# A change to a kernel

A Trainium2 kernel in Tile. Each change is traced through the code before it is run; then its result is given, and at the end why.

## The inputs

From the reference program:

~~~python
D_MODEL = 1024
BATCH = 1
SEQ = 256
DEPTH = 2
HEAD_DIM = 64
Q_BLOCK = 128
ROPE_THETA = 10000.0
EPS = 1e-6
NSA_HEADS = 8
NSA_KV_GROUPS = 2
NSA_CMP_LEN = 32
NSA_CMP_STRIDE = 16
NSA_CMP_HIDDEN = 128
NSA_SEL_LEN = 64
NSA_SEL_TOPK = 16
NSA_WINDOW = 512
FORCE_SCORE = 1e9
NSA_WIDTH = NSA_HEADS * HEAD_DIM
NSA_KV_WIDTH = NSA_KV_GROUPS * HEAD_DIM
FOX_HEADS = 8
FOX_WIDTH = FOX_HEADS * HEAD_DIM
MEM_LEN = 256
MEM_HEADS = 4
MEM_HEAD_DIM = 128
MEM_WIDTH = MEM_HEADS * MEM_HEAD_DIM
N_BRANCH = 3
IN_SPLITS = (NSA_WIDTH, 6 * NSA_KV_WIDTH, 3 * NSA_HEADS, NSA_WIDTH,
             3 * FOX_WIDTH, FOX_HEADS, FOX_WIDTH,
             MEM_WIDTH, MEM_WIDTH,
             N_BRANCH * D_MODEL)
IN_WIDTH = sum(IN_SPLITS)
kernel_name = 'hybrid_nsa_fox_memory_block'
_drawn_inputs = setup_inputs
def setup_inputs(seed: int = 0) -> dict:
    key = jax.random.key(seed)
    ks = jax.random.split(key, 24)
    f32 = jnp.float32
    L = DEPTH
    def nrm(k, shape, scale):
        return jax.random.normal(k, shape, f32) * scale
    def gain(k, shape):
        return 1.0 + 0.05 * jax.random.normal(k, shape, f32)
    cmp_in = NSA_CMP_LEN * HEAD_DIM
    return {
        'x': nrm(ks[0], (BATCH, SEQ, D_MODEL), 1.0),
        'mem': nrm(ks[1], (BATCH, MEM_LEN, D_MODEL), 1.0),
        'norm_g': gain(ks[2], (L, D_MODEL)),
        'mem_norm_g': gain(ks[3], (L, D_MODEL)),
        'w_in': nrm(ks[4], (L, D_MODEL, IN_WIDTH), D_MODEL ** -0.5),
        'nsa_q_norm': gain(ks[5], (L, HEAD_DIM)),
        'nsa_k_norm': gain(ks[6], (L, 3, HEAD_DIM)),
        'cmp_pe_k': nrm(ks[7], (L, NSA_CMP_LEN, HEAD_DIM), 0.1),
        'cmp_w1_k': nrm(ks[8], (L, cmp_in, NSA_CMP_HIDDEN), cmp_in ** -0.5),
        'cmp_w2_k': nrm(ks[9], (L, NSA_CMP_HIDDEN, HEAD_DIM), NSA_CMP_HIDDEN ** -0.5),
        'cmp_pe_v': nrm(ks[10], (L, NSA_CMP_LEN, HEAD_DIM), 0.1),
        'cmp_w1_v': nrm(ks[11], (L, cmp_in, NSA_CMP_HIDDEN), cmp_in ** -0.5),
        'cmp_w2_v': nrm(ks[12], (L, NSA_CMP_HIDDEN, HEAD_DIM), NSA_CMP_HIDDEN ** -0.5),
        'fox_q_norm': gain(ks[13], (L, HEAD_DIM)),
        'fox_k_norm': gain(ks[14], (L, HEAD_DIM)),
        'fox_f_bias': jax.random.uniform(ks[15], (L, FOX_HEADS), f32, 1.0, 4.0),
        'mem_q_norm': gain(ks[16], (L, MEM_HEAD_DIM)),
        'mem_k_norm': gain(ks[17], (L, MEM_HEAD_DIM)),
        'w_mem_kv': nrm(ks[18], (L, D_MODEL, 2 * MEM_WIDTH), D_MODEL ** -0.5),
        'w_branch_a': nrm(ks[19], (L, NSA_WIDTH, D_MODEL), NSA_WIDTH ** -0.5),
        'w_branch_b': nrm(ks[20], (L, FOX_WIDTH, D_MODEL), FOX_WIDTH ** -0.5),
        'w_branch_m': nrm(ks[21], (L, MEM_WIDTH, D_MODEL), MEM_WIDTH ** -0.5),
        'w_out': nrm(ks[22], (L, D_MODEL, D_MODEL), D_MODEL ** -0.5),
    }
def setup_inputs(seed=0):
    import zlib
    import numpy as np
    out = dict(_drawn_inputs(seed))
    spreads = {}
    factors = {'norm_g': 3.022,
     'mem_norm_g': 8.0,
     'nsa_q_norm': 8.0,
     'nsa_k_norm': 8.0,
     'cmp_pe_k': 8.0,
     'cmp_pe_v': 4.378,
     'fox_q_norm': 8.0,
     'fox_k_norm': 8.0,
     'mem_q_norm': 8.0,
     'mem_k_norm': 8.0}
    for name, (base, spread) in spreads.items():
        noise = np.random.default_rng([zlib.crc32(name.encode()), seed]).standard_normal(out[name].shape)
        drawn = base * np.exp(spread * noise) if base else spread * noise
        out[name] = __import__('jax').numpy.asarray(drawn.astype(out[name].dtype))
    for name, factor in factors.items():
        out[name] = (out[name] * factor).astype(out[name].dtype)
    return out
~~~

## The kernel

This version passes the check below. Parts that the changes do not touch are left out, as marked.

~~~python
from contextlib import ExitStack
import numpy as np
import concourse.bass as bass
import concourse.tile as tile
from concourse import mybir
from concourse._compat import with_exitstack
F32 = mybir.dt.float32
F32R = mybir.dt.float32r
AF = mybir.ActivationFunctionType
ALU = mybir.AluOpType
AXX = mybir.AxisListType.X
D = 1024
T = 256
NT = 2
NEG = -1e30
EPS = 1e-6
C_Q, C_K1, C_K2, C_SA = 0, 512, 1024, 1304
C_FQ, C_FK, C_FV, C_F, C_SB = 1816, 2328, 2840, 3352, 3360
C_MQ, C_SM, C_MG = 3872, 4384, 4896
def shape_constants():
    half = 32
    inv = (10000.0 ** (-np.arange(half, dtype=np.float32) / np.float32(half))).astype(np.float32)
# ... lines 23 to 25 left out
    sin2 = np.concatenate([-sin, sin], 1).reshape(NT, 128, 64).transpose(1, 0, 2)
    ident = np.eye(128, dtype=np.float32)
    p = np.arange(128)
    ntri = -(p[:, None] <= p[None, :]).astype(np.float32)
# ... lines 30 to 35 left out
    cm = np.where(p[None, :] <= p[:, None], 0.0, NEG).astype(np.float32)
    parts = [ident, cos2, sin2, ntri, even, odd, cmask, bmask, cm]
    cst = np.concatenate([a.reshape(128, -1) for a in parts], 1).astype(np.float32)
    return np.ascontiguousarray(cst)
def bcast(ap, parts, offset, n):
    return bass.AP(tensor=ap.tensor, offset=ap.offset + offset, ap=[[0, parts], [1, n]])
@with_exitstack
def hybrid_kernel(ctx: ExitStack, tc, I, cst_d, out_d):
    nc = tc.nc
    sb = ctx.enter_context(tc.tile_pool(name="sb", bufs=1))
    ps = ctx.enter_context(tc.tile_pool(name="ps", bufs=1, space=bass.MemoryType.PSUM))
    def S(shape, tag, bufs=1, dt=F32):
        return sb.tile(shape, dt, tag=tag, name=tag, bufs=bufs)
    def bank(tag, bufs):
        return lambda: ps.tile([128, 512], F32, tag=tag, name=tag, bufs=bufs)
    pmm, pS, pT, pO = bank("mm", 4), bank("S", 1), bank("T", 2), bank("O", 1)
    def T2():
        return S([128, 520], "t2", bufs=5)
    def split_rows(w, c0, n):
        k = w.shape[0]
        return [[w[r:r + 256, c0:c0 + n]] for r in range(0, k, 256)]
    def stream():
        def mkv(l):
            return split_rows(I["w_mem_kv"][l], 0, 512) + split_rows(I["w_mem_kv"][l], 512, 512)
        out = mkv(0)
        for l in range(2):
            w = I["w_in"][l]
            out += split_rows(w, C_K1, 512)
            out += [a + b for a, b in zip(split_rows(w, C_K2, 280), split_rows(w, C_F, 8))]
            out += split_rows(w, C_Q, 512) + [a + ["grd"] for a in split_rows(w, C_SA, 512)]
            cw = [[I[f"cmp_w1_{nm}"][l][r:r + 1024, :]] for nm in ("k", "v") for r in (0, 1024)]
            for a, b in zip(split_rows(w, C_FK, 512), cw):
                out += [a, b]
            for c in (C_FQ, C_FV, C_MQ, C_SB, C_SM, C_MG, C_MG + 512):
                out += split_rows(w, c, 512)
            for i, nm in enumerate("abm"):
                if i:
                    out += split_rows(w, C_MG + i * D, 512) + split_rows(w, C_MG + i * D + 512, 512)
                for n in (0, 512):
                    wb = I[f"w_branch_{nm}"][l]
                    if i == 0:
                        out += [[wb[g * 256 + r:g * 256 + r + 128, n:n + 512] for g in range(2)] for r in (0, 128)]
                    else:
                        out += split_rows(wb, n, 512)
            o0, o1 = split_rows(I["w_out"][l], 0, 512), split_rows(I["w_out"][l], 512, 512)
            out += o0[:2] + o1[:2] + o0[2:] + o1[2:]
            if l == 0:
                out += mkv(1)
        return out
    W = stream()
    loaded, parts = [], []
    RAW, LEAD, WB = 3, 1, 2
    def load_w():
        if len(loaded) == len(W):
            return
        spec = [c for c in W[len(loaded)] if c != "grd"]
        raw = S([128, 1024], "wraw", bufs=RAW)
        if spec[0].shape[0] == 128:
            v, n = raw.rearrange("p (k f) -> p k f", k=2), 512
# ... lines 95 to 107 left out
    def split_w():
# ... lines 109 to 111 left out
        k = v.shape[1]
        wh = S([128, 1024], "whi", bufs=WB, dt=F32R).rearrange("p (k f) -> p k f", k=k)
        wl = S([128, 1024], "wlo", bufs=WB, dt=F32R).rearrange("p (k f) -> p k f", k=k)
        if "grd" in W[len(parts)]:
            for j in range(2):
# ... lines 117 to 126 left out
    def next_w():
        q = used[0]
        used[0] += 1
        while len(parts) < min(q + 1 + LEAD, len(W)):
            while len(loaded) < min(len(parts) + RAW, len(W)) and len(loaded) <= len(parts):
                load_w()
            split_w()
        return parts[q]
    clock = [0]
    conts, units, pipe = [], [], [None, None]
    def later(d, fn):
        conts.append((clock[0] + d, fn))
    def tick():
        clock[0] += 1
        t_, p_ = pipe
        pipe[1], pipe[0] = t_, None
        if t_:
            t_.transpose()
        if p_:
            p_.product()
        if units:
            u_ = units.pop(0)
            u_.scores()
            pipe[0] = u_
        due = [c for c in conts if c[0] <= clock[0]]
        conts[:] = [c for c in conts if c[0] > clock[0]]
        for _, fn in due:
            fn()
    done_ = set()
    def mark(k):
        done_.add(k)
    def need(k):
        for _ in range(60):
            if k in done_:
                return
            tick()
        raise AssertionError(k)
    def gemm_steps(act, pp, g, last, consume):
        hi, lo = act[:2]
        wh, wl, n = next_w()
        for t in range(NT):
            ts = slice(t * 128, (t + 1) * 128)
            o_ = pp[t][:, :n]
            for k in range(2):
                kg = g * 2 + k
                nc.tensor.matmul(o_, hi[:, kg, ts], wh[:, k, :n], start=(kg == 0), stop=False)
                nc.tensor.matmul(o_, lo[:, kg, ts], wh[:, k, :n], start=False, stop=False)
                nc.tensor.matmul(o_, hi[:, kg, ts], wl[:, k, :n], start=False, stop=last and k == 1)
            if last:
                consume(t, o_)
        tick()
    def gemm(act, kk, consume, between=None):
        pp = [pmm(), pmm()]
        for g in range(kk // 2):
            gemm_steps(act, pp, g, g == kk // 2 - 1, consume)
            if between:
                between(g)
    cst = S([128, cst_d.shape[1]], "cst")
    mrow0 = S([128, NT, D], "big")
    def gain_rows(ap, offset):
        h = [S([128, 512], tag, bufs=2) for tag in ("PTh", "PTl")]
        for i in range(2):
            nc.sync.dma_start(h[i], bcast(ap, 128, offset + i * 512, 512))
        return h
# ... lines 191 to 200 left out
    def take(n):
        off[0] += n
        return cst[:, off[0] - n:off[0]]
    ident = take(128)
# ... lines 205 to 216 left out
    def evac(dst, src):
        evq[0] += 1
        if evq[0] % 2:
            nc.scalar.activation(dst, src, AF.Copy)
        else:
            nc.vector.tensor_copy(dst, src)
    def b3(ap, nh, w):
        return ap[:, :, None].to_broadcast([ap.shape[0], nh, w])
    def heads(p, n):
        return p.rearrange("p (h d) -> p h d", h=n)
    def rstd_of(ss, width, tag, scale=1.0):
        n = ss.shape[1]
        r = S([128, n], tag, bufs=4)
        nc.gpsimd.tensor_scalar(r, ss, 1.0 / width, EPS, op0=ALU.mult, op1=ALU.add)
        nc.gpsimd.tensor_tensor(r, r, mhalf[:, 0:n], op=ALU.pow)
        if not isinstance(scale, float) or scale != 1.0:
            nc.gpsimd.tensor_scalar(r, r, scale, None, op0=ALU.mult)
        return r
    def ss_heads(src, nh, w, scale=1.0):
        sq = T2()[:, :nh * w]
        ss = S([128, 8], "ss", bufs=6)[:, :nh]
        nc.scalar.activation(sq, src, AF.Square, scale=scale)
        nc.vector.tensor_reduce(ss, heads(sq, nh), axis=AXX, op=ALU.add)
        return ss
    def split_evac(hi, lo, src, scale=1.0):
        nc.scalar.activation(hi, src, AF.Copy, scale=scale)
        if isinstance(scale, float) and scale == 1.0:
            nc.vector.tensor_tensor(lo, src, hi.bitcast(F32), op=ALU.subtract)
        else:
            nc.vector.scalar_tensor_tensor(lo, src, scale, hi.bitcast(F32), op0=ALU.mult, op1=ALU.subtract)
    def act_pair(kk, tag):
        return [S([128, kk * T], tag + hl, bufs=2, dt=F32R).rearrange("p (k t) -> p k t", k=kk) for hl in "hl"]
    def to_T(dst, src, t, k0, scale=1.0):
        hi, lo = dst[:2]
        q = pT()
        for k in range(4):
            nc.tensor.transpose(q[:, k * 128:(k + 1) * 128], src[:, k * 128:(k + 1) * 128], ident)
        ts = slice(t * 128, (t + 1) * 128)
        split_evac(hi[:, k0:k0 + 4, ts], lo[:, k0:k0 + 4, ts], q.rearrange("p (k t) -> p k t", k=4), scale)
    def rope(dst, src, nh, Ct, St):
        tmp = heads(T2()[:, :nh * 64], nh)
        nc.vector.tensor_tensor(dst, src, Ct, op=ALU.mult)
        nc.vector.tensor_tensor(tmp[:, :, 0:32], src[:, :, 32:64], St[:, :, 0:32], op=ALU.mult)
        nc.vector.tensor_tensor(tmp[:, :, 32:64], src[:, :, 0:32], St[:, :, 32:64], op=ALU.mult)
        nc.gpsimd.tensor_tensor(dst, dst, tmp, op=ALU.add)
    def tb(ap, nh):
        return ap[:, None, :].to_broadcast([128, nh, 64])
    def mem_load():
        mrow = S([128, NT, D], "big")
        gb = gain_rows(I["mem_norm_g"], D)
        nc.sync.dma_start(mrow, I["mem"][0].rearrange("(t p) d -> p t d", p=128))
        return mrow, gb
    def mem_norm(mrow, gb, spread):
        mT = act_pair(8, "aT")
        rm = []
        for t in range(NT):
            xn = S([128, D], "t4", bufs=2)
            for k0 in (0, 4):
                ks = slice(k0 * 128, k0 * 128 + 512)
                nc.vector.tensor_tensor(xn[:, ks], mrow[:, t, ks], gb[k0 // 4], op=ALU.mult)
                def f(xn=xn, t=t, k0=k0):
                    to_T(mT, xn[:, k0 * 128:k0 * 128 + 512], t, k0)
# ... lines 279 to 282 left out
        def stats():
            for t in range(NT):
                ss = S([128, 1], "ssx", bufs=4)
                for j in range(2):
                    s2 = S([128, 1], "ssx2", bufs=4)
                    nc.scalar.activation(T2()[:, :512], mrow[:, t, j * 512:(j + 1) * 512], AF.Square, accum_out=s2)
                    if j == 0:
                        s1 = s2
                nc.gpsimd.tensor_tensor(ss, s1, s2, op=ALU.add)
                rm.append(rstd_of(ss, D, "rm"))
            mark("mem")
        if spread:
            later(5, stats)
# ... lines 296 to 298 left out
    def mem_kv(l, mT, rm):
        KT = [S([128, 4, T], f"mK{i}", dt=F32R) for i in range(2)]
        V = [S([128, NT, 512], f"mV{i}", dt=F32R) for i in range(2)]
        def on_k(t, p):
            ss = ss_heads(p, 4, 128, scale=rm[t])
            r = rstd_of(ss, 128, "rmk", rm[t])
            def s1():
                kn = T2()[:, :512]
                nc.vector.tensor_tensor(heads(kn, 4), heads(p, 4), b3(r, 4, 128), op=ALU.mult)
                def s2():
                    q = pT()
                    for h in range(4):
                        nc.tensor.transpose(q[:, h * 128:(h + 1) * 128], kn[:, h * 128:(h + 1) * 128], ident)
                    ts = slice(t * 128, (t + 1) * 128)
                    split_evac(KT[0][:, :, ts], KT[1][:, :, ts], q.rearrange("p (h t) -> p h t", h=4))
                later(1 + t, s2)
            later(1, s1)
        def on_v(t, p):
            nc.scalar.activation(V[0][:, t], p, AF.Copy, scale=rm[t])
            nc.vector.scalar_tensor_tensor(V[1][:, t], p, rm[t], V[0][:, t].bitcast(F32), op0=ALU.mult, op1=ALU.subtract)
        gemm(mT, 8, on_k)
        gemm(mT, 8, on_v)
        return KT, V
    class Out:
        def __init__(self, n, done):
            self.left, self.done, self.O = n, done, None
        def add(self, cols, lhsT, rhs):
            first = self.O is None
            if first:
                self.O = pO()
            nc.tensor.matmul(self.O[0:lhsT.shape[1], cols], lhsT, rhs, start=first, stop=False, skip_group_check=True)
        def close(self):
            self.left -= 1
            if self.left == 0:
                self.done(self.O)
    class Unit:
        def __init__(self, score, groups, diag, gate, order, product):
            self.score, self.groups, self.diag, self.gate, self.order, self.prod = score, groups, diag, gate, order, product
        def scores(self):
            sp = pS()
            self.score(sp)
            if self.diag:
                v = self.diag(sp)
                nc.vector.tensor_tensor(v, v, cm[:, None, :].to_broadcast([128, v.shape[1], 128]), op=ALU.add)
            m = S([128, 4], "m", bufs=4)
            d = S([128, 4], "d", bufs=4)
            self.P = S([128, 512], "P", bufs=2)
            n = 0
            for o_, w, c in self.groups:
                nc.vector.tensor_reduce(m[:, n:n + c], heads(sp[:, o_:o_ + w * c], c), axis=AXX, op=ALU.max, negate=True)
                for i in range(c):
                    k = slice(o_ + i * w, o_ + (i + 1) * w)
                    nc.scalar.activation(self.P[:, k], sp[:, k], AF.Exp, bias=m[:, n:n + 1], accum_out=d[:, n:n + 1])
                    n += 1
            d = d[:, :n]
            nc.vector.reciprocal(d, d)
            if self.gate is not None:
                g = self.gate()
                dg = d if len(g.shape) == 2 else heads(d, g.shape[1])
                nc.vector.tensor_tensor(dg, dg, g, op=ALU.mult)
            n = 0
            for o_, w, c in self.groups:
                P3 = heads(self.P[:, o_:o_ + w * c], c)
                nc.gpsimd.tensor_tensor(P3, P3, b3(d[:, n:n + c], c, w), op=ALU.mult)
                n += c
        def transpose(self):
            q = pT()
            for i, b in enumerate(self.order):
                nc.tensor.transpose(q[:, i * 128:(i + 1) * 128], self.P[:, b * 128:(b + 1) * 128], ident)
            w = 128 * len(self.order)
            self.PT = [S([128, 512], tag, bufs=2, dt=F32R)[:, :w] for tag in ("PTh", "PTl")]
            split_evac(self.PT[0], self.PT[1], q[:, :w])
        def product(self):
            self.prod(*self.PT)
    def fold(dst, O, rows, cols=slice(0, 512)):
        tm = T2()[0:64, :cols.stop - cols.start]
        nc.scalar.activation(tm, O[64:128, cols], AF.Copy)
        nc.vector.tensor_tensor(dst[rows], O[0:64, cols], tm, op=ALU.add)
    kcT = [S([128, 2, 16], f"kcT{i}", dt=F32R) for i in range(2)]
    for z_ in kcT:
        nc.gpsimd.memset(z_.bitcast(F32), 0.0)
    mT, rm = mem_norm(mrow0, gb0, False)
    load_w()
    load_w()
    for t in range(NT):
        nc.sync.dma_start(x[t], I["x"][0, t * 128:(t + 1) * 128, :])
    nc.sync.dma_start(cst[:, 128:], cst_d[:, 128:])
    for l in range(2):
        sm = S([128, 264], "smallp")
        g4 = sm[:, 0:256].rearrange("p (a d) -> p a d", a=4)
        nc.sync.dma_start(sm[:, 0:64], bcast(I["nsa_q_norm"], 128, l * 64, 64))
        nc.sync.dma_start(sm[:, 64:256], bcast(I["nsa_k_norm"], 128, l * 192, 192))
        fbias = sm[:, 256:264]
        nc.sync.dma_start(fbias, bcast(I["fox_f_bias"], 128, l * 8, 8))
        gb = gain_rows(I["norm_g"], l * D)
        gcol = S([128, 4], "gcol")
        nc.gpsimd.memset(gcol, 1.0)
        col = lambda name: I[name][l:l + 1, :].rearrange("a p -> p a")
        nc.sync.dma_start(gcol[0:64, 0:1], col("fox_q_norm"))
        nc.sync.dma_start(gcol[0:64, 1:2], col("fox_k_norm"))
# ... lines 399 to 405 left out
        fg = S([128, 1], "fg")
        mg = S([128, 1], "mg")
        Ct = S([128, NT, 3, 64], "Ct")
        St = S([128, NT, 3, 64], "St")
        def tables():
            nc.gpsimd.memset(fg, 1.0)
            nc.gpsimd.tensor_tensor(fg[0:64], gcol[0:64, 0:1], gcol[0:64, 1:2], op=ALU.mult)
            nc.gpsimd.tensor_scalar(fg[0:64], fg[0:64], 0.125, None, op0=ALU.mult)
            nc.gpsimd.tensor_tensor(mg, gcol[:, 2:3], gcol[:, 3:4], op=ALU.mult)
            nc.gpsimd.tensor_scalar(mg, mg, 128.0 ** -0.5, None, op0=ALU.mult)
            for i, a in enumerate((0, 2, 3)):
                gv = g4[:, a, :]
                for t in range(NT):
                    nc.gpsimd.tensor_tensor(Ct[:, t, i, :], cos[:, t, :], gv, op=ALU.mult)
                    nc.gpsimd.tensor_tensor(St[:, t, i, 0:32], sin[:, t, 0:32], gv[:, 32:64], op=ALU.mult)
                    nc.gpsimd.tensor_tensor(St[:, t, i, 32:64], sin[:, t, 32:64], gv[:, 0:32], op=ALU.mult)
        later(2, tables)
        hT = act_pair(8, "aT")
        def norm_x():
            for t in range(NT):
                xn = S([128, D], "t4", bufs=2)
                ss = S([128, 1], "ssx", bufs=4)
                nc.scalar.activation(xn, x[t], AF.Square, accum_out=ss)
                r = rstd_of(ss, D, "rx")
                def f(t=t, xn=xn, r=r):
                    for k0 in (0, 4):
                        ks = slice(k0 * 128, k0 * 128 + 512)
                        nc.vector.scalar_tensor_tensor(xn[:, ks], x[t][:, ks], r, gb[k0 // 4],
                                                       op0=ALU.mult, op1=ALU.mult)
                        later(1 + k0 // 4 + t, lambda k0=k0: to_T(hT, xn[:, k0 * 128:k0 * 128 + 512], t, k0))
                later(1 + t, f)
            later(5, lambda: mark(("h", l)))
        later(1, norm_x)
        need("mem")
        mKT, mV = mem_kv(l, mT, rm)
        done_.discard("mem")
        need(("h", l))
        KH = S([128, 2, 2, T], "KH", dt=F32R)
        KL = S([128, 2, T], "KL", dt=F32R)
# ... lines 445 to 447 left out
        def rope_k(t, p, i):
            r = rstd_of(ss_heads(p, 2, 64), 64, "rk")
            kr = heads(T2()[:, :128], 2)
            rope(kr, heads(p, 2), 2, tb(Ct[:, t, i, :], 2), tb(St[:, t, i, :], 2))
            def s1():
                nc.vector.tensor_tensor(kr, kr, b3(r, 2, 64), op=ALU.mult)
                def s2():
                    q = pT()
                    nc.tensor.transpose(q[:, 0:128], kr.rearrange("p h d -> p (h d)"), ident)
                    ts = slice(t * 128, (t + 1) * 128)
                    for g in range(2):
                        gs, os_ = slice(g * 64, (g + 1) * 64), slice(64 - g * 64, 128 - g * 64)
                        nc.scalar.activation(KH[gs, g, i - 1, ts], q[gs, 0:128], AF.Copy)
                        nc.vector.tensor_copy(KH[os_, g, i - 1, ts], q[gs, 0:128])
                        nc.vector.tensor_tensor(KL[gs, i - 1, ts], q[gs, 0:128], KH[gs, g, i - 1, ts].bitcast(F32),
                                                op=ALU.subtract)
                later(1 + t, s2)
            later(1, s1)
        VN = S([128, 2, NT, 2, 128], "VN", dt=F32R)
        def put_v(t, p, br):
            hi, lo = VN[:, br, t, :, 0:64], VN[:, br, t, :, 64:128]
            nc.scalar.activation(hi, heads(p, 2), AF.Copy)
            nc.vector.tensor_tensor(lo, heads(p, 2), hi.bitcast(F32), op=ALU.subtract)
        def on_k1(t, p):
            nc.scalar.activation(kcr[:, t, 1], heads(p[:, 128:256], 2), AF.Copy)
            put_v(t, p[:, 384:512], 0)
            rope_k(t, p[:, 256:384], 1)
            rope(kcr[:, t, 0], heads(p[:, 0:128], 2), 2, tb(cos[:, t, :], 2), tb(sin[:, t, :], 2))
        def on_k2(t, p):
            put_v(t, p[:, 128:256], 1)
            nc.scalar.activation(gat[:, t], p[:, 256:280].rearrange("p (h c) -> p h c", c=3), AF.Tanh, scale=0.5)
            nc.vector.tensor_tensor(fz[:, t], p[:, 280:288], fbias, op=ALU.add)
            rope_k(t, p[:, 0:128], 2)
# ... lines 481 to 483 left out
        def compress_in(i):
# ... lines 485 to 490 left out
            L = T2()[:, :480].rearrange("p (c g n) -> p c g n", c=16, g=2)
# ... lines 492 to 496 left out
            L3 = L.rearrange("p c g n -> p c (g n)")
            def s1():
                nc.scalar.activation(Lhl[i][:, :, 0:30], L3, AF.Copy)
                nc.vector.tensor_tensor(Lhl[i][:, :, 30:60], L3, Lhl[i][:, :, 0:30].bitcast(F32), op=ALU.subtract)
# ... lines 501 to 505 left out
        def forget():
# ... lines 507 to 512 left out
            nc.scalar.activation(fe, fe, AF.Exp, scale=-1.0)
            def s1():
                nc.vector.tensor_scalar(fu, fe, 2.0, None, op0=ALU.add)
                nc.vector.reciprocal(fu, fu)
                nc.vector.tensor_tensor(fu, fu, fe, op=ALU.mult)
                nc.vector.tensor_tensor(fe, fu, fu, op=ALU.mult)
                nc.vector.tensor_scalar(fw, fe, 1.0 / 17, None, op0=ALU.mult)
                for k in (15, 13, 11, 9, 7, 5, 3):
                    nc.vector.scalar_tensor_tensor(fw, fw, 1.0 / k, fe, op0=ALU.add, op1=ALU.mult)
                nc.vector.scalar_tensor_tensor(fw, fw, 1.0, fu, op0=ALU.add, op1=ALU.mult)
                nc.vector.scalar_tensor_tensor(lf.rearrange("p t h -> p (t h)"), fw, -2.0, fm,
                                               op0=ALU.mult, op1=ALU.add)
            later(1, s1)
            def s2():
                cp = pT()
                nc.tensor.matmul(cp[:, 0:8], ntri, lf[:, 0, :], start=True, stop=True)
                nc.tensor.matmul(cp[:, 8:16], ntri, lf[:, 1, :], start=True, stop=False)
                nc.tensor.matmul(cp[:, 8:16], nones, lf[:, 0, :], start=False, stop=True)
                nc.vector.tensor_copy(ncs.rearrange("p t h -> p (t h)"), cp[:, 0:16])
            later(2, s2)
        later(1, forget)
        QA = S([128, 2, 4, T], "big", dt=F32R)
        def on_q(t, p):
            r = rstd_of(ss_heads(p, 8, 64), 64, "rq", scale=0.125)
            qr = heads(T2()[:, :512], 8)
            rope(qr, heads(p, 8), 8, tb(Ct[:, t, 0, :], 8), tb(St[:, t, 0, :], 8))
            def s1():
                qp = T2()[:, :512].rearrange("p (j g d) -> p j g d", j=4, g=2)
                for g in range(2):
                    nc.vector.tensor_tensor(qp[:, :, g, :], qr[:, g * 4:g * 4 + 4, :], b3(r[:, g * 4:g * 4 + 4], 4, 64),
                                            op=ALU.mult)
                def s2():
                    q = pT()
                    for j in range(4):
                        nc.tensor.transpose(q[:, j * 128:(j + 1) * 128], qp[:, j].rearrange("p g d -> p (g d)"), ident)
                    q = q.rearrange("p (j t) -> p j t", j=4)
                    ts = slice(t * 128, (t + 1) * 128)
                    for g in range(2):
                        gs, os_ = slice(g * 64, (g + 1) * 64), slice(64 - g * 64, 128 - g * 64)
                        nc.scalar.activation(QA[gs, g, :, ts], q[gs], AF.Copy)
                        nc.vector.tensor_tensor(QA[os_, g, :, ts], q[gs], QA[gs, g, :, ts].bitcast(F32),
                                                op=ALU.subtract)
                later(1 + t, s2)
            later(1, s1)
        gemm(hT, 8, on_q)
        def on_silu(dst):
            def f(_, p):
                th = T2()[:, :512]
                nc.scalar.activation(th, p, AF.Tanh, scale=0.5)
                nc.vector.scalar_tensor_tensor(dst(_), th, 1.0, p, op0=ALU.add, op1=ALU.mult)
            return f
        def silu_path_T():
            sg = S([128, 4, T], "sg", bufs=2)
            hi, lo = hT
            pp = [pmm(), pmm()]
            for q in range(4):
                wh, wl, _ = next_w()
                for j in range(4):
                    o_ = pp[j // 2][:, (j % 2) * 256:(j % 2 + 1) * 256]
                    for k in range(2):
                        kg = q * 2 + k
                        ch, cl = [w_[:, k, j * 128:(j + 1) * 128] for w_ in (wh, wl)]
                        nc.tensor.matmul(o_, ch, hi[:, kg, :], start=(kg == 0 and j % 2 == 0), stop=False,
                                         skip_group_check=True)
                        nc.tensor.matmul(o_, ch, lo[:, kg, :], start=False, stop=False, skip_group_check=True)
                        nc.tensor.matmul(o_, cl, hi[:, kg, :], start=False, stop=(kg == 7), skip_group_check=True)
                    if q == 3 and j % 2:
                        on_silu(lambda i: sg[:, 2 * i:2 * i + 2, :].rearrange("p j t -> p (j t)"))(j // 2, pp[j // 2])
                tick()
            return sg
        sgA = silu_path_T()
        Vc = S([128, 512], "Vc").rearrange("p (r g d) -> p r g d", r=4, g=2)
        def compress_out(i, hp):
            ch = S([60, 128], "cmph", bufs=2)
            nc.scalar.activation(ch, hp[0:60, 0:128], AF.Copy)
            def s1():
                q = pT()
                nc.tensor.transpose(q[:, 0:60], ch, ident[0:60, 0:60])
                hs = S([128, 30], "cmphs", bufs=2)
                nc.vector.tensor_reduce(hs, q[:, 0:60].rearrange("p (a n) -> p n a", a=2), axis=AXX, op=ALU.add)
                th = S([128, 30], "cmpth", bufs=2)
                nc.scalar.activation(th, hs, AF.Tanh, scale=0.5)
                def s2():
                    if i == 0:
                        sT = S([128, 30], "sT")
                        nc.vector.scalar_tensor_tensor(sT, th, 1.0, hs, op0=ALU.add, op1=ALU.mult)
                        later(1, lambda: key(sT))
                    else:
                        sT = S([128, 4, 2, 16], "sTv")
                        nc.gpsimd.memset(sT, 0.0)
                        nc.vector.scalar_tensor_tensor(hs, th, 1.0, hs, op0=ALU.add, op1=ALU.mult)
                        nc.vector.tensor_copy(sT[:, :, :, 0:15], heads(hs, 2)[:, None].to_broadcast([128, 4, 2, 15]))
                        later(1, lambda: value(sT))
                later(1, s2)
            def key(sT):
                kp = pT()
                nc.tensor.matmul(kp[0:30, 0:64], sT, w2[:, 0, :], start=True, stop=True)
                kk = S([30, 64], "ckk")
# ... lines 611 to 615 left out
                def s4():
# ... lines 617 to 619 left out
                    def s5():
                        q2 = pT()
                        nc.tensor.transpose(q2[:, 0:30], kn.rearrange("p g d -> p (g d)"), ident[0:30, 0:30])
                        nc.scalar.activation(kcT[0][:, :, 0:15], heads(q2[:, 0:30], 2), AF.Copy)
                        for g in range(2):
                            gs = slice(g * 64, (g + 1) * 64)
                            nc.vector.tensor_tensor(kcT[1][gs, g, 0:15], q2[gs, g * 15:g * 15 + 15],
                                                    kcT[0][gs, g, 0:15].bitcast(F32), op=ALU.subtract)
                    later(1, s5)
                later(1, s4)
            def value(sT):
                vp = pT()
                nc.tensor.matmul(vp[:, 0:64], sT.rearrange("p r g n -> p (r g n)"), w2[:, 1, :], start=True, stop=True)
                nc.vector.tensor_tensor(Vc.rearrange("p r g d -> p (r g) d"), vp[:, 0:64][:, None, :].to_broadcast([128, 8, 64]), b3(bmask, 8, 64),
                                        op=ALU.mult)
            later(1, s1)
        cbox = []
        def compress_step(j):
# ... lines 638 to 650 left out
        class Cmp:
            def __init__(self, t, done):
                self.t, self.done = t, done
            def scores(self):
                t = self.t
                sp = pS()[:, 0:128].rearrange("p (h n) -> p h n", n=16)
                ts = slice(t * 128, (t + 1) * 128)
                for g in range(2):
                    for r in range(4):
                        nc.tensor.matmul(sp[:, 2 * r + g, :], QA[:, g, r, ts], kcT[0][:, g, :], start=True, stop=False)
                        nc.tensor.matmul(sp[:, 2 * r + g, :], QA[:, g, r, ts], kcT[1][:, g, :], start=False, stop=True)
                sm_ = S([128, 8, 15], "csm")
                nc.vector.tensor_tensor(sm_, sp[:, :, 0:15], cmask[:, t, None, :].to_broadcast([128, 8, 15]), op=ALU.add)
                m = S([128, 8], "cm")
                nc.vector.tensor_reduce(m, sm_, axis=AXX, op=ALU.max)
                nc.vector.tensor_scalar(m, m, -1e29, None, op0=ALU.max)
                nc.vector.tensor_tensor(sm_, sm_, b3(m, 8, 15), op=ALU.subtract)
                self.e = S([128, 8, 16], "ce")
                nc.gpsimd.memset(self.e, 0.0)
                nc.scalar.activation(self.e[:, :, 0:15], sm_, AF.Exp)
                def norm():
                    e, d = self.e, S([128, 8], "cd")
                    nc.vector.tensor_reduce(d, e, axis=AXX, op=ALU.add)
                    nc.vector.tensor_scalar(d, d, 0.5, None, op0=ALU.max)
                    nc.vector.reciprocal(d, d)
                    nc.vector.tensor_tensor(heads(d, 4), heads(d, 4), gat[:, t, :, 0].rearrange("p (g r) -> p r g", g=2),
                                            op=ALU.mult)
                    nc.vector.tensor_tensor(e, e, b3(d, 8, 16), op=ALU.mult)
                norm()
            def transpose(self):
                q = pT()
                nc.tensor.transpose(q[:, 0:128], self.e.rearrange("p h n -> p (h n)"), ident)
                self.eT = S([128, 128], "eT")
                evac(self.eT, q[:, 0:128])
            def product(self):
                O = pO()
                for r in range(4):
                    nc.tensor.matmul(O[:, r * 128:(r + 1) * 128], Vc[:, r].rearrange("p g d -> p (g d)"), self.eT,
                                     start=True, stop=True)
                self.done(O)
        oa_ = act_pair(4, "oT")
        def nsa_units(t):
            ts = slice(t * 128, (t + 1) * 128)
            sw = S([128, 512], "o")
            def done_c(O):
                nc.vector.tensor_tensor(sw, sw, O, op=ALU.add)
                s3 = heads(sw, 4)
                nc.vector.scalar_tensor_tensor(s3, s3, 0.25, sgA[:, :, ts], op0=ALU.mult, op1=ALU.mult)
                split_evac(oa_[0][:, :, ts], oa_[1][:, :, ts], s3)
                mark(("oTa", l, t))
            res = []
            for g in range(2):
                gs = slice(g * 64, (g + 1) * 64)
                out = Out(2 if t == 0 else 4, lambda O, gs=gs: fold(sw, O, gs))
                for br in ((None,) if t == 0 else (0, 1)):
                    for r0 in (0, 2):
                        def score(sp, br=br, g=g, r0=r0, gs=gs):
                            if br is None:
                                kh, kl = KH[:, g, :, 0:128], KL[gs, :, 0:128]
                            else:
                                kh, kl = KH[:, g, br, :], KL[gs, br, :]
                            for j in range(2):
                                o_ = sp[:, j * 256:(j + 1) * 256]
                                nc.tensor.matmul(o_, QA[:, g, r0 + j, ts], kh, start=(j == 0), stop=False,
                                                 skip_group_check=True)
                                nc.tensor.matmul(o_, QA[gs, g, r0 + j, ts], kl, start=False, stop=(j == 1),
                                                 skip_group_check=True)
                        def product(ph, pl, br=br, g=g, r0=r0, out=out):
                            cols = slice(r0 * 128, (r0 + 2) * 128)
                            for b in range(2):
                                v = VN[:, b, 0, g] if br is None else VN[:, br, b, g]
                                out.add(cols, v, ph[:, b * 256:(b + 1) * 256])
                                out.add(cols, v[:, 0:64], pl[:, b * 256:(b + 1) * 256])
                            out.close()
                        h0 = g * 4 + r0
                        if br is None:
                            args = ([(0, 128, 4)], lambda sp: heads(sp, 4), lambda h0=h0: gat[:, t, h0:h0 + 2, 1:3])
                        else:
                            args = ([(0, 256, 2)], lambda sp: heads(sp, 2)[:, :, 128:256],
                                    lambda h0=h0, br=br: gat[:, t, h0:h0 + 2, 1 + br])
                        res.append(Unit(score, *args, (0, 2, 1, 3), product))
            res.append(Cmp(t, done_c))
            return res
        fqT, fkT = S([65, 8, T], "fqT"), S([65, 8, T], "fkT")
        fV = S([128, NT, 8, 128], "fV", dt=F32R)
        def on_fv(t, p):
            nc.scalar.activation(fV[:, t, :, 0:64], heads(p, 8), AF.Copy)
            nc.vector.tensor_tensor(fV[:, t, :, 64:128], heads(p, 8), fV[:, t, :, 0:64].bitcast(F32), op=ALU.subtract)
        def on_fqk(dst, is_q):
            def f(t, p):
                r = rstd_of(ss_heads(p, 8, 64), 64, "rf")
                def s1():
                    z = heads(T2(), 8)
                    nc.vector.tensor_tensor(z[:, :, 0:64], heads(p, 8), b3(r, 8, 64), op=ALU.mult)
                    if is_q:
                        nc.gpsimd.memset(z[:, :, 64:65], 1.0)
                    else:
                        nc.gpsimd.tensor_copy(z[:, :, 64], ncs[:, t, :])
                    def s2(h0):
                        q = pT()
                        for h in range(4):
                            nc.tensor.transpose(q[0:65, h * 128:(h + 1) * 128], z[:, h0 + h, :], ident)
                        d = dst[:, h0:h0 + 4, t * 128:(t + 1) * 128]
                        s = q[0:65].rearrange("p (h t) -> p h t", h=4)
                        if is_q:
                            nc.scalar.activation(d, s, AF.Copy, scale=fg[0:65])
                        else:
                            evac(d, s)
                    later(1 + t, lambda: s2(0))
                    later(2 + t, lambda: s2(4))
                later(1, s1)
            return f
        gemm(hT, 8, on_fqk(fkT, False), between=compress_step)
        for t in range(NT):
            units.extend(nsa_units(t))
        gemm(hT, 8, on_fqk(fqT, True))
        gemm(hT, 8, on_fv)
        def merge_gate():
            th = [S([128, NT, 512], "t4", bufs=2) for n in range(2)]
            for n in range(2):
                gemm(hT, 8, lambda t, p: nc.scalar.activation(th[n][:, t], p, AF.Tanh, scale=0.5))
            return th
        u = S([128, NT, D], "big")
        uT = None
        def branch(i, act, th, key):
            need(("oT" + key, l, 0))
            need(("oT" + key, l, 1))
            for n in range(2):
                def f(t, p, n=n):
                    uv, tn = u[:, t, n * 512:(n + 1) * 512], th[n][:, t]
                    if i == 0:
                        nc.vector.scalar_tensor_tensor(uv, tn, 1.0, p, op0=ALU.add, op1=ALU.mult)
                    else:
                        nc.vector.scalar_tensor_tensor(tn, tn, 1.0, p, op0=ALU.add, op1=ALU.mult)
                        nc.gpsimd.tensor_tensor(uv, uv, tn, op=ALU.add)
                    if i == 2:
                        later(2 if n == 0 else 1, lambda: to_T(uT, uv, t, n * 4, 0.5))
                gemm(act, 4, f)
        mq = [S([128, 4, T], f"mq{i}", dt=F32R) for i in range(2)]
        def on_mq(t, p):
            r = rstd_of(ss_heads(p, 4, 128), 128, "rmk")
            def s1():
                z = T2()[:, :512]
                nc.vector.tensor_tensor(heads(z, 4), heads(p, 4), b3(r, 4, 128), op=ALU.mult)
                def s2():
                    q = pT()
                    for h in range(4):
                        nc.tensor.transpose(q[:, h * 128:(h + 1) * 128], z[:, h * 128:(h + 1) * 128], ident)
                    ts = slice(t * 128, (t + 1) * 128)
                    split_evac(mq[0][:, :, ts], mq[1][:, :, ts], q.rearrange("p (h t) -> p h t", h=4), mg)
                later(1 + t, s2)
            later(1, s1)
        gemm(hT, 8, on_mq)
        sgB = silu_path_T()
        ob_ = act_pair(4, "oT")
        def fox_units():
            res = []
            for h0 in range(0, 8, 2):
                def done(O, h0=h0):
                    pr = T2()[:, :256]
                    for j in range(2):
                        fold(pr, O, slice(j * 64, (j + 1) * 64), slice(j * 256, (j + 1) * 256))
                    nc.vector.scalar_tensor_tensor(pr, pr, 0.5, sgB[:, h0 // 2, :], op0=ALU.mult, op1=ALU.mult)
                    split_evac(ob_[0][:, h0 // 2, :], ob_[1][:, h0 // 2, :], pr)
                    if h0 == 6:
                        mark(("oTb", l, 0))
                        mark(("oTb", l, 1))
                out = Out(2, done)
                for h in (h0, h0 + 1):
                    def score(sp, h=h):
                        nc.tensor.matmul(sp[:, 0:128], fqT[:, h, 0:128], fkT[:, h, 0:128], start=True, stop=False,
                                         skip_group_check=True)
                        nc.tensor.matmul(sp[:, 128:384], fqT[:, h, 128:256], fkT[:, h, :], start=False, stop=True,
                                         skip_group_check=True)
                    def product(ph, pl, h=h, out=out):
                        c = (h % 2) * 256
                        for kb in range(2):
                            cols, ks = slice(c + kb * 128, c + 256), slice(kb * 256, 256 + kb * 128)
                            out.add(cols, fV[:, kb, h, :], ph[:, ks])
                            out.add(cols, fV[:, kb, h, 0:64], pl[:, ks])
                        out.close()
                    res.append(Unit(score, [(0, 128, 1), (128, 256, 1)],
                                    lambda sp: sp.rearrange("p (a b) -> p a b", b=256)[:, :, 0:128],
                                    None, (0, 1, 2), product))
            return res
        units.extend(fox_units())
        sgM = silu_path_T()
        om_ = act_pair(4, "oT")
        def mem_units():
            res = []
            for h0 in (0, 2):
                def done(O, h0=h0):
                    pr = T2()[:, :512]
                    nc.vector.scalar_tensor_tensor(heads(pr, 2), heads(O, 2), 0.5, sgM[:, h0:h0 + 2, :],
                                                   op0=ALU.mult, op1=ALU.mult)
                    split_evac(om_[0][:, h0:h0 + 2, :], om_[1][:, h0:h0 + 2, :], heads(pr, 2))
                    mark(("oTm", l, h0 // 2))
                out = Out(2, done)
                for j in range(2):
                    h = h0 + j
                    def score(bank_, h=h):
                        for t in range(NT):
                            ts = slice(t * 128, (t + 1) * 128)
                            o_ = bank_[:, t * 256:(t + 1) * 256]
                            for i_, (a, b) in enumerate(((0, 0), (1, 0), (0, 1))):
                                nc.tensor.matmul(o_, mq[a][:, h, ts], mKT[b][:, h, :], start=(t == 0 and i_ == 0),
                                                 stop=(i_ == 2), skip_group_check=True)
                    def product(ph, pl, h=h, j=j, out=out):
                        cols = slice(j * 256, (j + 1) * 256)
                        for b in range(2):
                            vh, vl = [v[:, b, h * 128:(h + 1) * 128] for v in mV]
                            bs = slice(b * 256, (b + 1) * 256)
                            out.add(cols, vh, ph[:, bs])
                            out.add(cols, vh, pl[:, bs])
                            out.add(cols, vl, ph[:, bs])
                        out.close()
                    res.append(Unit(score, [(0, 256, 2)], None, None, (0, 2, 1, 3), product))
            return res
        units.extend(mem_units())
        th = merge_gate()
        branch(0, oa_, th, "a")
        th = merge_gate()
        branch(1, ob_, th, "b")
        th = merge_gate()
        uT = act_pair(8, "aT")
        branch(2, om_, th, "m")
        pp = [[pmm() for t in range(NT)] for n in range(2)]
        def on_out(n):
            def f(t, p):
                ns = slice(n * 512, (n + 1) * 512)
                nc.vector.tensor_tensor(x[t][:, ns], p, x[t][:, ns], op=ALU.add)
                if l == 1:
                    nc.sync.dma_start(out_d[0, t * 128:(t + 1) * 128, ns], x[t][:, ns])
            return f
        for n, g in ((0, 0), (0, 1), (1, 0), (1, 1), (0, 2), (0, 3), (1, 2), (1, 3)):
            gemm_steps(uT, pp[n], g, g == 3, on_out(n))
            if l == 0 and (n, g) == (1, 1):
                mrow, gbm = mem_load()
                box = []
                later(1, lambda: box.append(mem_norm(mrow, gbm, True)))
        if l == 0:
            mT, rm = box[0]
    while conts or units or pipe[0] or pipe[1]:
        tick()
_INS = ['x', 'mem', 'norm_g', 'mem_norm_g', 'w_in', 'nsa_q_norm', 'nsa_k_norm',
        'cmp_pe_k', 'cmp_w1_k', 'cmp_w2_k', 'cmp_pe_v', 'cmp_w1_v', 'cmp_w2_v',
        'fox_q_norm', 'fox_k_norm', 'fox_f_bias', 'mem_q_norm', 'mem_k_norm', 'w_mem_kv',
        'w_branch_a', 'w_branch_b', 'w_branch_m', 'w_out']
def kernel(**inputs):
# ... lines 900 to 905 left out
    for name, a in named:
        arrays[f"in_{name}_dram"] = a
        aps[name] = nc.dram_tensor(f"in_{name}_dram", a.shape, mybir.dt.from_np(a.dtype), kind="ExternalInput").ap()
    out = nc.dram_tensor("out_0_dram", (1, T, D), F32, kind="ExternalOutput").ap()
# ... lines 910 to 914 left out
~~~

## The check

Each version is built for the chip and then run in the instruction-level simulator with its race detector on. The run must end, and the outputs must be finite and agree with the reference within bounds. A version can fail by a data race, a semaphore race, a deadlock, NaN or inf, wrong values, a read of memory that it has not written, or a refusal by the build. The simulator fills memory that was never written with NaN and refuses most reads of bytes that still belong to an earlier tile. Tile gives a tile its slot at its first write; tiles of one tag take their slots in the order in which the code first writes them, while other ready work may be reordered; a deadlock over slots is found when the kernel is built. The race detector takes semaphore waits and drains, with what follows from them, as order. Queue order serves between TensorE's matmuls and transposes, except in the row-tile case below; on another engine it does not order a compute instruction's write after an earlier compute instruction's read, whatever the distance. It also counts as data races, when nothing orders them, two engines on one PSUM bank and 32-partition quadrant, reads included; two matmuls from different row tiles of one tiling mode into one bank and quadrant; and two Pool instructions in which different Q7 cores both read or both write the same 16 partitions, the cores being counted from each operand's start partition. A wait on an engine's compute instruction covers its earlier compute instructions. Most reads of SBUF or PSUM bytes last written under another tensor's name are refused, padding included.

## Change 1, to the kernel above

~~~diff
--- before.py
+++ after.py
@@ -66,7 +66,7 @@
             cw = [[I[f"cmp_w1_{nm}"][l][r:r + 1024, :]] for nm in ("k", "v") for r in (0, 1024)]
             for a, b in zip(split_rows(w, C_FK, 512), cw):
                 out += [a, b]
-            for c in (C_FQ, C_FV, C_MQ, C_SB, C_SM, C_MG, C_MG + 512):
+            for c in (C_FQ, C_FV, C_SB, C_SM, C_MG, C_MG + 512, C_MQ):
                 out += split_rows(w, c, 512)
             for i, nm in enumerate("abm"):
                 if i:
@@ -371,7 +371,7 @@
         def product(self):
             self.prod(*self.PT)
     def fold(dst, O, rows, cols=slice(0, 512)):
-        tm = T2()[0:64, :cols.stop - cols.start]
+        tm = S([128, 512], "tm", bufs=2)[0:64, :cols.stop - cols.start]
         nc.scalar.activation(tm, O[64:128, cols], AF.Copy)
         nc.vector.tensor_tensor(dst[rows], O[0:64, cols], tm, op=ALU.add)
     kcT = [S([128, 2, 16], f"kcT{i}", dt=F32R) for i in range(2)]
@@ -691,7 +691,7 @@
         oa_ = act_pair(4, "oT")
         def nsa_units(t):
             ts = slice(t * 128, (t + 1) * 128)
-            sw = S([128, 512], "o")
+            sw = S([128, 512], "o", bufs=2)
             def done_c(O):
                 nc.vector.tensor_tensor(sw, sw, O, op=ALU.add)
                 s3 = heads(sw, 4)
@@ -731,7 +731,7 @@
                         res.append(Unit(score, *args, (0, 2, 1, 3), product))
             res.append(Cmp(t, done_c))
             return res
-        fqT, fkT = S([65, 8, T], "fqT"), S([65, 8, T], "fkT")
+        fqT, fkT = [S([128, 8, T], n)[0:65] for n in ("fqT", "fkT")]
         fV = S([128, NT, 8, 128], "fV", dt=F32R)
         def on_fv(t, p):
             nc.scalar.activation(fV[:, t, :, 0:64], heads(p, 8), AF.Copy)
@@ -786,28 +786,13 @@
                     if i == 2:
                         later(2 if n == 0 else 1, lambda: to_T(uT, uv, t, n * 4, 0.5))
                 gemm(act, 4, f)
-        mq = [S([128, 4, T], f"mq{i}", dt=F32R) for i in range(2)]
-        def on_mq(t, p):
-            r = rstd_of(ss_heads(p, 4, 128), 128, "rmk")
-            def s1():
-                z = T2()[:, :512]
-                nc.vector.tensor_tensor(heads(z, 4), heads(p, 4), b3(r, 4, 128), op=ALU.mult)
-                def s2():
-                    q = pT()
-                    for h in range(4):
-                        nc.tensor.transpose(q[:, h * 128:(h + 1) * 128], z[:, h * 128:(h + 1) * 128], ident)
-                    ts = slice(t * 128, (t + 1) * 128)
-                    split_evac(mq[0][:, :, ts], mq[1][:, :, ts], q.rearrange("p (h t) -> p h t", h=4), mg)
-                later(1 + t, s2)
-            later(1, s1)
-        gemm(hT, 8, on_mq)
         sgB = silu_path_T()
         ob_ = act_pair(4, "oT")
         def fox_units():
             res = []
             for h0 in range(0, 8, 2):
                 def done(O, h0=h0):
-                    pr = T2()[:, :256]
+                    pr = S([128, 256], "pr")
                     for j in range(2):
                         fold(pr, O, slice(j * 64, (j + 1) * 64), slice(j * 256, (j + 1) * 256))
                     nc.vector.scalar_tensor_tensor(pr, pr, 0.5, sgB[:, h0 // 2, :], op0=ALU.mult, op1=ALU.mult)
@@ -835,6 +820,25 @@
             return res
         units.extend(fox_units())
         sgM = silu_path_T()
+        th = merge_gate()
+        while units:
+            tick()
+        mq_ = S([128, 2, 4, T], "fqT", dt=F32R)
+        mq = [mq_[:, i] for i in range(2)]
+        def on_mq(t, p):
+            r = rstd_of(ss_heads(p, 4, 128), 128, "rmk")
+            def s1():
+                z = T2()[:, :512]
+                nc.vector.tensor_tensor(heads(z, 4), heads(p, 4), b3(r, 4, 128), op=ALU.mult)
+                def s2():
+                    q = pT()
+                    for h in range(4):
+                        nc.tensor.transpose(q[:, h * 128:(h + 1) * 128], z[:, h * 128:(h + 1) * 128], ident)
+                    ts = slice(t * 128, (t + 1) * 128)
+                    split_evac(mq[0][:, :, ts], mq[1][:, :, ts], q.rearrange("p (h t) -> p h t", h=4), mg)
+                later(1 + t, s2)
+            later(1, s1)
+        gemm(hT, 8, on_mq)
         om_ = act_pair(4, "oT")
         def mem_units():
             res = []
@@ -867,7 +871,6 @@
                     res.append(Unit(score, [(0, 256, 2)], None, None, (0, 2, 1, 3), product))
             return res
         units.extend(mem_units())
-        th = merge_gate()
         branch(0, oa_, th, "a")
         th = merge_gate()
         branch(1, ob_, th, "b")
~~~

### Trace

1. The hunks, in order.
 - `stream()`: moves `C_MQ` from third to last of the seven 512-column blocks. Order of weights only.
 - `fold`: `tm` leaves tag "t2" for a new tag "tm", [128,512], bufs=2, view [0:64].
 - `nsa_units`: `sw`, tag "o", goes from bufs 1 to 2.
 - `fqT`, `fkT`: tiles become [128,8,T], viewed at rows 0:65, same tags.
 - The `mq0`/`mq1` tiles, `on_mq` and `gemm(hT, 8, on_mq)` are removed before `sgB`.
 - fox `done`: `pr` moves from "t2" to a new tag "pr", [128,256], bufs=1.
 - After `sgM`: adds `th = merge_gate()`, `while units: tick()`, tile `mq_` [128,2,4,T] under tag "fqT", then `on_mq` and its gemm.
 - The first `th = merge_gate()` after `units.extend(mem_units())` is removed.

2. Does the weight order still match consumption? After the FK gemm the code calls `gemm(hT, 8, on_fqk(fqT, True))` (FQ), `gemm(hT, 8, on_fv)` (FV), `sgB` (SB), `sgM` (SM), `merge_gate` (MG, MG+512), and `gemm(hT, 8, on_mq)` (MQ). `branch(0)` then takes the w_branch_a chunks. The list is `(C_FQ, C_FV, C_SB, C_SM, C_MG, C_MG + 512, C_MQ)` with four chunks each, followed by the branch-a entries. It matches entry by entry. The shape cases in `load_w` and `split_w` are partly left out, but the chunk shapes are unchanged.

3. Space. Removed: mq0 and mq1, each 4*256*4 = 4096 B per partition, 8192 B in all. Added: tm 2*2048 = 4096, a second "o" slot 2048, pr 1024, total 7168 B. fqT and fkT stay at 8*256*4 = 8192 B per partition, and `mq_` is 2*4*256*4 = 8192 B, the same slot size. The total shrinks by 1024 B.

4. `fold`. ScalarE writes `tm` from `O[64:128, cols]`, and VectorE reads the same [0:64] view with the same width. Each call covers what it reads. `pr` is written in rows 0:64 and 64:128 for all 256 columns by the two folds (j=0,1) before the `scalar_tensor_tensor`. With bufs=1 the next `pr` waits for the `split_evac` of the last one, which depends on nothing later. Closed.

5. `sw` with two slots: the t=0 and t=1 tiles are each filled by two folds (rows gs, g=0 and 1) before `done_c` reads them. More slots only loosen the waits.

6. Is the "fqT" slot free for `mq_`? fqT is read only in the fox `score`, called by `u_.scores()` when a unit is popped. `while units: tick()` empties the list, so all 8 fox scores are emitted before `mq_` can be written. In layer 1, fqT follows `mq_`; the mem scores are emitted before `need(("oTm", l, 0))` returns in layer 0's branch 2. No slot cycle appears. `mq[0]` and `mq[1]` are legal F32R views, and the two s2 calls together fill every byte of them.

7. "oT" has bufs=2 and three `act_pair` pairs: oa_, ob_, om_. Could om_ be written before oa_'s last read is emitted? With the pipe empty, mem unit 0 is scored at the first tick after the extension, unit 1 at the second, and unit 1's product (hence `done`) comes at the fourth. `branch(0)` makes 2 x 2 gemm_steps, each with its matmuls before `tick()`, so the fourth tick follows the last read of oa_. Closed, provided the pipe really starts empty: the loop leaves one fox unit in pipe[0], and the four ticks of the MQ gemm flush it.

8. That count raises another question: when are the bytes of `mq` written relative to that first tick? Let c be the clock during the last gemm_steps of `gemm(hT, 8, on_mq)`. `consume(t, o_)` runs on_mq for t=0 and t=1; each does `later(1, s1)`, due at c+1. The closing `tick()` sets the clock to c+1. Units are empty, so it only runs the due s1 calls. These write z and call `later(1 + t, s2)`: s2 for t=0 is due at c+2, for t=1 at c+3. No `split_evac` into mq has been emitted when the gemm returns.

9. What ticks lie between that return and the first mem score? `om_ = act_pair(4, "oT")` and the class of closures make none. `units.extend(mem_units())` makes none. The removed `th = merge_gate()` used to give 8 ticks here. `branch(0, oa_, th, "a")` starts with `need(("oTa", l, 0))` and `need(("oTa", l, 1))`. Both Cmp units precede the fox units in the list and were drained, with their products, before or during the loop and the MQ gemm, so the marks exist and `need` returns without ticking. Next come gemm_steps for n=0, g=0, its matmuls, and `tick()` with clock c+2.

10. Order inside that tick: `u_ = units.pop(0)` then `u_.scores()` comes before `due = [c for c in conts if c[0] <= clock[0]]`. So mem unit 0's `score` issues, for t=0 and t=1, `nc.tensor.matmul(o_, mq[a][:, h, ts], mKT[b][:, h, :], ...)`, and only afterwards does s2 for t=0 run its `split_evac(mq[0][:, :, ts], mq[1][:, :, ts], ...)`. At c+3 unit 1 scores, again before s2 of t=1. Thus unit 0 reads all of its mq columns unwritten, and unit 1 reads those of t=1 unwritten.

11. Could anything supply the order? Dependencies follow the order in which instructions are traced; a matmul traced before the write becomes an earlier read, and the later write is ordered after it. No wait can make the matmul see the s2 data. In layer 0 the slot last held fqT's data, so the bytes belong to an earlier tile's name; rows 65:128 of it were never written under fqT at all. Before the change, the MQ gemm was followed by the `sgB` and `sgM` ticks, and the s2 calls finished long before the mem scores.

12. Rest: removing the second merge_gate position leaves `th` ("t4", bufs 2) allocated and filled before branch 0, and still consumed there before the next merge_gate. No fault.

13. Weighing: the only fault found is a trace-order one, certain on every schedule: mem unit 0's score matmuls read `mq_` before its first write. The forecast is a refused read of unwritten or stale tile bytes. A builder complaint at the read of a tile without a slot is a smaller possibility, as is a scheduling deadlock.

Verdict before the run: it reads memory that it has not written, or goes out of bounds (chance of passing: 3 in 100).

### Result

The version read memory that it had not written, or went out of bounds.

~~~text
RuntimeError: Attempt to read data for sbuf tensor fqT_2598 (id: 460) accessed memory that's potentially conflicting with
  - fqT_1029 (line 48, id: 193)
~~~

## Trying a fix

Step 10 found this fault. The reader fqT_2598 is `mq_`, named after its tag; fqT_1029, from line 48 in `S`, is the earlier `fqT` whose bytes remain. The repair must emit both `s2` calls before any mem unit is scored.

~~~diff
--- before.py
+++ after.py
@@ -840,4 +840,6 @@
             later(1, s1)
         gemm(hT, 8, on_mq)
+        while conts:
+            tick()
         om_ = act_pair(4, "oT")
         def mem_units():
~~~

The loop ticks at c+2 and c+3, so both `split_evac` calls fill `mq_` before `units.extend(mem_units())`. It allocates nothing, and the fourth tick of branch 0 still follows the last read of `oa_`. One risk is `sgM`, now written before the last read of `sgA` is emitted, though the build accepted that order. Another is `fqT` of layer 1, which reuses bytes of `mq_` but reads only rows 0:65. Chance of passing: 87 in 100.

The patched version passed the check.

The run confirms the order fault and the cure: with the two `s2` calls emitted before the mem units are queued, the reads of `mq_` pass, and no second fault shows (not run on a chip). The build again accepted the `sgM` order that the forecast named. The patch gives up only the placing of those `s2` calls in the first ticks of branch 0. No other printed place needs mending.

## Why change 1 failed

The deciding rule, that most reads of bytes of an earlier tile are refused, is the check's and the message shows it. Before the change, the 4 ticks of `sgB` and the 4 of `sgM` stood between the MQ gemm and `units.extend(mem_units())`, and queued fox units came first. Values on a chip would be wrong too (not run): by the code the matmuls come first and would use stale data as queries.

The trace in hindsight. The cause was reached properly; steps 8 to 10 decided it.

Step 7, "the loop leaves one fox unit in pipe[0]", is false. There are 14 nsa units, and FQ, FV and `sgB` tick 12 times, leaving 2. With 8 fox units that makes 10; `sgM` leaves 6, and `merge_gate`'s 8 ticks score and flush them. The loop makes no trips and the pipe is already empty. So step 6's "`while units: tick()` empties the list" is false too, since `merge_gate` had emptied it, though its conclusion about the fox scores stands.

Step 9, "used to give 8 ticks here", is false as a count of ticks before the first mem score. That `merge_gate` followed the extension: its first four ticks scored the remaining fox units, and its fifth scored mem unit 0.

The result settles step 13's doubts: the build accepted the kernel and no deadlock came. The verdict rested on no left-out line.

To carry over. When a gemm whose consumer defers its writes with `later` is moved next to the units that read them, count the ticks between, and note that `tick()` scores a unit before it runs due continuations.
